# A change to a kernel

A Trainium2 kernel in Tile for eight cores. Each change is traced through the code before it is run; then its result is given, and at the end why.

## The inputs

From the reference program:

~~~python
D_MODEL = 1024
BATCH = 1
SEQ = 1024
DEPTH = 1
D_PLE = 256
RET_HEAD_DIM = 128
RET_WIDTH = D_MODEL // 2
RET_HEADS = RET_WIDTH // RET_HEAD_DIM
RET_CHUNK = 128
RWKV_HEAD_DIM = 64
RWKV_WIDTH = D_MODEL - RET_WIDTH
RWKV_HEADS = RWKV_WIDTH // RWKV_HEAD_DIM
DECAY_LORA = 64
AAA_LORA = 64
GATE_LORA = 128
D_FF = ((8 * D_MODEL + 3 * 256 - 1) // (3 * 256)) * 256
RET_COLS = 4 * RET_WIDTH
RWKV_COLS = 3 * RWKV_WIDTH + DECAY_LORA + AAA_LORA + GATE_LORA
IN_COLS = RET_COLS + RWKV_COLS
NORM_EPS = 1e-6
RET_GN_EPS = 1e-5
RWKV_GN_EPS = 64e-5
kernel_name = "hybrid_retention_rwkv7_parallel_heads"
_first_inputs = setup_float32
_narrow_inputs = setup_float32
~~~

The reference program's inputs, by name, type and shape, before any split over the cores:

~~~text
x: bfloat16 [1, 1024, 1024]
p: bfloat16 [1, 1, 1024, 256]
norm_mix_w: bfloat16 [1, 1024]
w_in: bfloat16 [1, 1024, 3840]
ret_norm_w: bfloat16 [1, 512]
rw_mu: bfloat16 [1, 1792]
rw_w0: bfloat16 [1, 512]
rw_w2: bfloat16 [1, 64, 512]
rw_a0: bfloat16 [1, 512]
rw_a2: bfloat16 [1, 64, 512]
rw_g2: bfloat16 [1, 128, 512]
rw_k_k: bfloat16 [1, 512]
rw_k_a: bfloat16 [1, 512]
rw_r_k: bfloat16 [1, 8, 64]
rw_ln_w: bfloat16 [1, 512]
rw_ln_b: bfloat16 [1, 512]
w_o: bfloat16 [1, 1024, 1024]
norm_ffn_w: bfloat16 [1, 1024]
w_gate: bfloat16 [1, 1024, 2816]
w_up: bfloat16 [1, 1024, 2816]
w_down: bfloat16 [1, 2816, 1024]
norm_ple_w: bfloat16 [1, 1024]
w_ple_gate: bfloat16 [1, 1024, 1024]
w_ple_up: bfloat16 [1, 256, 1024]
final_norm_w: bfloat16 [1024]
~~~

## The kernel

This version passes the check below. Parts that the changes do not touch are left out, as marked.

~~~python
from contextlib import ExitStack
import numpy as np
import ml_dtypes
import concourse.bass as bass
from concourse import mybir
from concourse.libnrt import PhysicalAddress
from concourse.replica_groups import get_dma_mask_from_physical, logical_to_physical_core_id
BF = mybir.dt.bfloat16
F32 = mybir.dt.float32
ALU = mybir.AluOpType
ACT = mybir.ActivationFunctionType
ALL8 = ("core_a", "core_b", "hbm")
GROUPS = [list(range(8))]
LC = 0.5 * float(np.exp(-0.5))
# ... lines 15 to 28 left out
def _constants():
    bf = ml_dtypes.bfloat16
    i = np.arange(128)
    ident = np.eye(128, dtype=np.float32)
# ... lines 33 to 35 left out
    lt = (i[:, None] < i[None, :]).astype(np.float32)
    le = (i[:, None] <= i[None, :]).astype(np.float32)
# ... lines 38 to 50 left out
    ph = np.repeat(ang.astype(np.float32), 2)[:, None].astype(np.float64) * pos[None, :]
    trig = np.concatenate([np.cos(ph), np.sin(ph)], axis=1).astype(bf)
    lg = np.log(1.0 - 2.0 ** (-5.0 - np.arange(4)))
    rmask = np.stack([le * np.exp(-l * (i[:, None] + 1.0)) for l in lg]).astype(bf)
    rcol = np.stack(
# ... lines 56 to 58 left out
def kernel(tc, ins, outs):
    nc = tc.nc
    out = outs[0]
    V, S, G, PE, SP = nc.vector, nc.scalar, nc.gpsimd, nc.tensor, nc.sync
    pid = nc.partition_id()
# ... lines 64 to 68 left out
    def mm(o, l, r, start=True, stop=True, skip=False):
        return PE.matmul(o, lhsT=l, rhs=r, start=start, stop=stop, skip_group_check=skip)
# ... lines 71 to 84 left out
    with wpool as wp, pool as kp, ExitStack() as wu_stack, tc.psum_pool(name="ps1", bufs=1) as pp:
# ... lines 86 to 97 left out
        mhalf = kp.tile([128, 8], F32, name="mhalf")
        eps = kp.tile([128, 4], F32, name="eps")
        fnw = kp.tile([128, 1024], BF, name="fnw")
        ident = pack[:, 0:128]
        rotm = pack[:, 128:256]
        lt = pack[:, 256:384]
        le = pack[:, 384:512]
# ... lines 105 to 113 left out
        with tc.sbuf_pool(name="p1", bufs=1) as p1, ExitStack() as pm_stack:
# ... lines 115 to 118 left out
            wq = pm.tile([128, 8, 128], BF, name="wq")
# ... lines 120 to 123 left out
            rmask = p1.tile([128, 128], BF, name="rmask")
            rcol = p1.tile([128, 3], F32, name="rcol")
# ... lines 126 to 130 left out
            lnb = p1.tile([128, 64], BF, name="lnb")
            rnw = p1.tile([128, 512], BF, name="rnw")
# ... lines 133 to 159 left out
            late(
                va[4:5, :].rearrange("o (h f) -> o h f", h=2),
                mu[0:1024].rearrange("(o s w) -> o s w", o=1, s=2)[:, :, bass.ds(pid * 64, 64)],
            )
            late(va[5:6, :].rearrange("o (h f) -> o h f", h=2), dup(ins["rw_k_k"][0:1, :]))
            late(twice(0), dup(mu[bass.ds(1024 + pid * 64, 64)].rearrange("(o p) -> o p", o=1)))
            late(twice(1), dup(ins["rw_k_a"][0:1, :]))
            late(twice(2), dup(ins["rw_r_k"][0, 0:1, :]))
            wdma(w3[:, :, 64:128], win[:, :, bass.ds(3072 + pid * 64, 64)], 1)
            wdma(w3[:, :, 0:64], win[:, :, bass.ds(1024 + pid * 64, 64)])
            wdma(wk[:], win[:, :, bass.ds(512 + (pid // 2) * 128, 128)])
            wdma(wq[:], win[:, :, bass.ds((pid // 2) * 128, 128)])
# ... lines 172 to 175 left out
            wdma(rmask[:], rmask_d[bass.ds(pid // 2, 1), :, :].rearrange("o p f -> (o p) f"))
            wdma(rcol[:], rcol_d[bass.ds(pid // 2, 1), :, :].rearrange("o p f -> (o p) f"))
            wdma(rnw[:], ins["ret_norm_w"][0:1, :].partition_broadcast(128))
            wdma(lnw[:], ins["rw_ln_w"][0:1, :].partition_broadcast(128))
            wdma(lnb[:], ins["rw_ln_b"][0:1, :].partition_broadcast(128))
# ... lines 181 to 187 left out
            wur = ins["w_up"][0].rearrange("(k p) f -> p k f", p=128)
            def wload(dst, src):
                for f0 in range(0, 2816, 512):
                    fn = min(512, 2816 - f0)
                    for k in range(0, 8, 4):
                        wdma(dst[:, k : k + 4, f0 : f0 + fn], src[:, k : k + 4, f0 : f0 + fn])
            wload(wg, wgr)
            wdma(fnw[:], ins["final_norm_w"].rearrange("(o d) -> o d", o=1).partition_broadcast(128))
            if True:
                def bank(n, b, dt=F32, w=512):
                    return pp.tile([128, w], dt, name=n, tag=f"b{b}", bufs=1)
                class Two:
                    def __init__(self, n, b):
                        self.t = [bank(f"{n}_{h}", b + h) for h in range(2)]
                    def __getitem__(self, idx):
                        p, f = idx
                        h = f.start // 512
                        return self.t[h][p, f.start - 512 * h : f.stop - 512 * h]
                ALLP = slice(0, 128)
                xnA = pm.tile([128, 9, 8, 128], BF, name="xnA")
                V.memset(xnA[:, 0, :, 127:128], 0.0)
                lrA = pm.tile([128, 9, 128], BF, name="lrA")
                V.memset(lrA[:, 0, 127:128], 0.0)
                V.tensor_scalar(st[:, 1:2], st[:, 0:1], 1.0 / 1024, 1e-6, op0=ALU.mult, op1=ALU.add)
                G.tensor_tensor(st[:, 2:3], st[:, 1:2], mhalf[:, 0:1], op=ALU.pow)
# ... lines 213 to 215 left out
                PE.transpose(pnm[:, 0:8], nmr[:], ident[0:8, 0:8])
                V.tensor_copy(vecf[:, 16:24], pnm[:, 0:8])
                pt = bank("ptx", 0, BF, 1024)
                for k in range(8):
                    PE.transpose(pt[:, k * 128 : (k + 1) * 128], xn[:, k * 128 : (k + 1) * 128], ident)
# ... lines 221 to 223 left out
                for z in range(2):
                    K = slice(4 * z, 4 * z + 4)
                    V.tensor_tensor(
                        xnO[:, K],
                        pt[:, 512 * z : 512 * z + 512].rearrange("p (k t) -> p k t", k=4),
                        vecf[:, 16 + 4 * z : 20 + 4 * z].unsqueeze(2).broadcast_to([128, 4, 128]),
# ... lines 230 to 234 left out
                with tc.collective(replica_groups=GROUPS, shared_outs=[xnA[:, 1:9], lrA[:, 1:9]], sems=3) as cc:
                    inc0 = cc.remote_dma_broadcast_einops(xnA[:, 1:9, 0:4], xnO[:, 0:4], remote_sem=cc.sems[0], repeat="R p k t -> S p R k t")
                    inc1 = cc.remote_dma_broadcast_einops(lrA[:, 1:9], lrO[:], remote_sem=cc.sems[1], repeat="R p t -> S p R t")
                    inc2 = cc.remote_dma_broadcast_einops(xnA[:, 1:9, 4:8], xnO[:, 4:8], remote_sem=cc.sems[2], repeat="R p k t -> S p R k t")
                    cc.wait_inc(cc.sems[0], inc0, acquire=[xnA[:, 1:9, 0:4]])
                    cc.wait_inc(cc.sems[1], inc1, acquire=[lrA[:, 1:9]])
                    cc.wait_inc(cc.sems[2], inc2, acquire=[xnA[:, 1:9, 4:8]])
                gw = p1.tile([128, 512], BF, name="gw")
# ... lines 243 to 246 left out
                S.activation(gth[:], psg[:], ACT.Tanh, scale=0.5)
                S.copy(gw[:], psg[:])
                G.tensor_scalar(gth[:], gth[:], 0.5, 0.5, op0=ALU.mult, op1=ALU.add)
                G.tensor_tensor(gw[:], gw[:], gth[:], op=ALU.mult)
                pva = bank("pva", 3, BF, 40)
                PE.transpose(pva[:, 0:6], va[:], ident[0:6, 0:6])
                om = p1.tile([128, 10], F32, name="om")
                V.tensor_scalar(om[:, 1:3], pva[:, 0:2], -1.0, 1.0, op0=ALU.mult, op1=ALU.add)
                V.tensor_copy(vecf[:, 1:3], pva[:, 0:2])
                V.tensor_scalar(om[:, 4:6], pva[:, 2:4], 0.5, None, op0=ALU.mult)
                V.tensor_scalar(om[:, 0:1], pva[:, 4:5], -1.0, 1.0, op0=ALU.mult, op1=ALU.add)
                V.tensor_copy(vecf[:, 0:1], pva[:, 4:5])
                V.tensor_scalar(om[:, 6:7], pva[:, 5:6], -1.0, None, op0=ALU.mult)
                rkw = p1.tile([128, 2], BF, name="rkw")
                def columns():
                    pvr = bank("pvr", 1, BF, 40)
                    PE.transpose(pvr[:, 0:3], vr[0:3, :], ident[0:3, 0:3])
                    V.tensor_copy(vecf[:, 3:4], pvr[:, 0:1])
                    V.tensor_copy(vecf[:, 7:9], pvr[:, 1:3])
                    V.tensor_scalar(om[:, 3:4], vecf[:, 3:4], -1.0, 1.0, op0=ALU.mult, op1=ALU.add)
                    V.tensor_scalar(om[:, 7:8], vecf[:, 7:8], 0.5, None, op0=ALU.mult)
                    V.tensor_scalar(om[:, 8:9], vecf[:, 7:8], -0.5, 1.0, op0=ALU.mult, op1=ALU.add)
                    V.tensor_scalar(rkw[:], half, vecf[:, 8:9], None, op0=ALU.mult)
                prevc = p1.tile([128, 8], BF, name="prevc")
# ... lines 271 to 274 left out
                def proj_one(dst, w, h, k):
                    mm(
                        dst[:].rearrange("p (r t) -> p r t", r=4),
                        w[:, k, 0:128],
                        xnA[:, 1 + 4 * h : 5 + 4 * h, k, :],
# ... lines 280 to 300 left out
                kn, sq, at, am, bt, m_, kt, rt, rkk = (wt(n) for n in ("kn", "sq", "at", "am", "bt", "m_", "kt", "rt", "rkk"))
# ... lines 302 to 305 left out
                vtok = p1.tile([128, 8, 128], BF, name="vtok")
# ... lines 307 to 316 left out
                def q_proj(nm, w, h, k):
                    if k == 0:
                        psqk[h] = bank(f"ps{nm}{h}", h)
                        if h == 0:
                            raw[nm] = pm.tile([128, 1024], BF, name="raw" + nm, tag="rp", bufs=5)
                    proj_one(psqk[h], w, h, k)
                    if k == 7:
                        S.copy(raw[nm][:, h * 512 : h * 512 + 512], psqk[h][:])
                def products(nm, E):
                    rc = pm.tile([128, 1024], BF, name="rc" + nm, tag="rp", bufs=5)
                    rs2 = pm.tile([128, 1024], BF, name="rs" + nm, tag="rp", bufs=5)
                    E.tensor_tensor(rc[:], raw[nm][:], trig[:, 0:1024], op=ALU.mult)
                    E.tensor_tensor(rs2[:], raw[nm][:], trig[:, 1024:2048], op=ALU.mult)
                    rot[nm] = (rc, rs2)
                def v_tok():
                    pv = bank("pv", 5, BF, 1024)
                    for c in range(8):
# ... lines 334 to 340 stand in the diff
                        mm(psd[:, 0:1], w5g[:, k, :], prevc[:, k : k + 1], start=(k == 0), stop=(k == 7))
                    S.activation(gd[:], psd[:, 1:129], ACT.Copy, scale=om[:, 2:3])
                    V.scalar_tensor_tensor(gd[:], psd[:, 0:128], vecf[:, 2:3], gd[:], op0=ALU.mult, op1=ALU.add)
# ... lines 344 to 351 stand in the diff
                        mm(psm[ALLP, c * 128 : (c + 1) * 128], lh[H, T], rh[H, T])
                    dst = p1.tile([128, 8, 128], BF, name=nm + "T", tag="m_" + nm, bufs=1)
# ... lines 354 to 360 stand in the diff
                            G.tensor_tensor(dst[:, G4], dst[:, G4], mb, op=ALU.mult)
                    mats[nm] = dst
                def low_block(X21):
                    p21 = bank("p21", 5, BF)
                    for c in range(8):
                        PE.transpose(p21[0:64, c * 64 : c * 64 + 64], X21[P2, c, :], ident[P2, P2])
                    XT12 = c64("XT12", "XT12", 1)
                    G.tensor_copy(XT12[P2], idc[P2].unsqueeze(1).broadcast_to([64, 8, 64]))
                    S.copy(XT12[0:64].rearrange("p c t -> p (c t)"), p21[0:64, :])
                    mats["XT12"] = XT12
                def w_keys():
                    pta = bank("pta", 5, BF)
                    for j in range(4):
                        PE.transpose(pta[:, j * 128 : (j + 1) * 128], at[:, j * 128 : (j + 1) * 128], ident)
                    V.tensor_tensor(
                        Wa[:, :, 0:64].rearrange("p (g j) f -> p g j f", g=2),
                        pta[:].rearrange("p (j g f) -> p g j f", j=4, g=2),
                        n2[:].unsqueeze(3).broadcast_to([128, 2, 4, 64]),
                        op=ALU.mult,
                    )
                def w_values():
                    psq = bank("psq0", 5)
# ... lines 383 to 390 stand in the diff
                    S.copy(tk[:].rearrange("p j f -> p (j f)"), ptt[:])
                    mats[nm] = tk
                def where(c):
                    g, j = divmod(c, 4)
                    return slice(64 * g, 64 * g + 64), j * 128
                def block_mm(dst, lh, rh, start=True):
                    for c in range(8):
                        for b in range(2):
                            B = slice(64 * b, 64 * b + 64)
                            mm(dst[B, c * 64 : c * 64 + 64], lh[B, c, :], rh[B, c, :], start=start, skip=not start)
                ps4 = [bank(f"ps4{h}", 2 + h) for h in range(2)]
                t4 = [f32("t4r"), f32("t4k")]
                lrf = lrA[:].rearrange("p r t -> p (r t)")
                def shift5(h):
                    C = slice(h * 512, (h + 1) * 512)
                    V.tensor_scalar(t5[:, C], lrf[:, 128 + 512 * h : 640 + 512 * h], om[:, 1:2], None, op0=ALU.mult)
                    V.tensor_scalar(h5[:, C], lrf[:, 127 + 512 * h : 639 + 512 * h], vecf[:, 1:2], None, op0=ALU.mult)
                    V.tensor_tensor(h5[:, C], h5[:, C], t5[:, C], op=ALU.add)
                    S.activation(h5[0:64, C], h5[0:64, C], ACT.Tanh)
                def scale4(s, h):
                    P, H = slice(64 * s, 64 * s + 64), slice(64 * h, 64 * h + 64)
                    S.activation(t4[s][H, :], ps4[h][P, :], ACT.Copy, scale=om[P, 0:1])
                def shift4(s, h):
                    P, H = slice(64 * s, 64 * s + 64), slice(64 * h, 64 * h + 64)
# ... lines 415 to 417 left out
                    else:
                        V.scalar_tensor_tensor(hh[H, 0:1], ps4[0][P, 511:512], vecf[P, 0:1], t4[s][H, 0:1], op0=ALU.mult, op1=ALU.add)
                    V.scalar_tensor_tensor(hh[H, 1:512], ps4[h][P, 0:511], vecf[P, 0:1], t4[s][H, 1:512], op0=ALU.mult, op1=ALU.add)
                def lora(h):
                    H = slice(64 * h, 64 * h + 64)
# ... lines 423 to 435 left out
                S.activation(thz[:], psz[:], ACT.Tanh, scale=0.5, bias=om[:, 4:5])
                S.activation(ta[:], psa[:], ACT.Tanh, scale=0.5, bias=om[:, 5:6])
                G.tensor_scalar(am[:], ta[:], -0.5, -0.5, op0=ALU.mult, op1=ALU.add)
                gcum, gc, ngp = f32("gcum"), f32("gc"), f32("ngp")
                gv = gcum[:].rearrange("p (j t) -> p j t", j=4)
                cmid = p1.tile([128, 5], F32, name="cmid")
                V.tensor_tensor_scan(gcum[:], thz[:], onesf[:].broadcast_to([128, 512]), 0.0, op0=ALU.add, op1=ALU.add)
                V.tensor_copy(cmid[:, 0:4].unsqueeze(2), gv[:, :, 63:64])
                V.tensor_tensor(gc[:].rearrange("p (j t) -> p j t", j=4), gv, cmid[:, 0:4].unsqueeze(2).broadcast_to([128, 4, 128]), op=ALU.subtract)
                G.tensor_tensor(ngp[:], thz[:], gc[:], op=ALU.subtract)
# ... lines 446 to 448 left out
                S.activation(Gi[:], gc[:], ACT.Exp, scale=LC)
                shift4(1, 1)
                S.activation(Gp[:], ngp[:], ACT.Exp, scale=LC, bias=eps[:, 3:4])
                S.activation(sq[:], k_[:], ACT.Square, scale=om[:, 6:7])
                V.tensor_tensor(am[:], am[:], Gi[:], op=ALU.mult)
                V.tensor_scalar(kn[:], k_[:], om[:, 6:7], None, op0=ALU.mult)
                V.tensor_tensor(bt[:], kn[:], am[:], op=ALU.mult)
                V.tensor_tensor(at[:], kn[:], Gp[:], op=ALU.mult)
                scale4(0, 0)
                scale4(0, 1)
                S.activation(Gf[:], gc[:], ACT.Exp, scale=-LC)
# ... lines 460 to 463 left out
                G.tensor_scalar(m_[:], ta[:], om[:, 7:8], om[:, 8:9], op0=ALU.mult, op1=ALU.add)
                G.tensor_tensor(k2[:], k_[:], m_[:], op=ALU.mult)
                G.tensor_tensor(kt[:], k2[:], Gi[:], op=ALU.mult)
                k_items = [lambda h=h, k=k: q_proj("k", wk, h, k) for h in range(2) for k in range(8)]
                q_items = [lambda h=h, k=k: q_proj("q", wq, h, k) for h in range(1) for k in range(8)]
# ... lines 469 to 474 left out
                V.reciprocal(n2[:], n2[:])
                n2c = n2[:].rearrange("p h j -> p (h j)")
                n2b = n2c.unsqueeze(2).broadcast_to([128, 8, 64])
                V.tensor_tensor(M2[:], gtc.unsqueeze(1).broadcast_to([128, 8, 64]), n2b, op=ALU.mult)
                P2 = slice(64, 128)
                X = c64("x0", "X")
                psx = [bank(f"psx{g}", 4 + g) for g in range(2)]
                for g in range(2):
                    for c in range(4 * g, 4 * g + 4):
                        H, t0 = where(c)
                        for b in range(2):
                            T = slice(t0 + 64 * b, t0 + 64 * b + 64)
                            mm(psx[g][64 * b : 64 * b + 64, (c % 4) * 64 : (c % 4) * 64 + 64], at[H, T], bt[H, T])
                for g in range(2):
                    G4 = slice(4 * g, 4 * g + 4)
                    V.tensor_tensor(X[:, G4], psx[g][:, 0:256].rearrange("p (c t) -> p c t", c=4), M2[:, G4], op=ALU.mult)
                fil(8)
                pxt = bank("pxt", 5, BF)
                for c in range(8):
                    for b in range(2):
                        B = slice(64 * b, 64 * b + 64)
                        PE.transpose(pxt[B, c * 64 : c * 64 + 64], X[B, c, :], ident[B, B])
                XT = c64("xt0", "XT")
                S.copy(flat(XT), pxt[:])
                for h in range(2):
                    C = slice(h * 512, h * 512 + 512)
                    S.activation(t3[64:128, C], ps3[h][64:128, :], ACT.Copy, scale=om[64:128, 3:4])
                    S.activation(vsh[64:128, C], ps3[h][64:128, :], ACT.Copy, scale=vecf[64:128, 3:4])
                    S.copy(vT[0:64, C], ps3[h][0:64, :])
                G.tensor_copy(vT[64:128, 0:1], t3[64:128, 0:1])
                G.tensor_tensor(vT[64:128, 1:1024], vsh[64:128, 0:1023], t3[64:128, 1:1024], op=ALU.add)
# ... lines 506 to 508 left out
                V.tensor_tensor(TT[:], XT[:], idc.unsqueeze(1).broadcast_to([128, 8, 64]), op=ALU.add)
                fil(3)
                psX, psXT = bank("psX", 2), bank("psXT", 3)
                psT = bank("psT", 4)
                for lev in range(1, 6):
                    block_mm(psX, XT, X)
                    Xn = c64(f"x{lev}", "X")
                    V.tensor_copy(flat(Xn), psX[:])
                    if lev < 5:
                        block_mm(psXT, X, XT)
                        XTn = c64(f"xt{lev}", "XT")
                        S.copy(flat(XTn), psXT[:])
                        XT = XTn
                    X = Xn
                    if lev == 1:
                        mm(psT[:], ident, flat(TT), skip=True)
                        fil(2)
                        w_keys()
# ... lines 527 to 537 stand in the diff
                        for c in range(8):
                            H, t0 = where(c)
                            mm(ps21[c // 4][P2, (c % 4) * 64 : (c % 4) * 64 + 64], at[H, t0 + 64 : t0 + 128], bt[H, t0 : t0 + 64])
                        for g in range(2):
                            G4 = slice(4 * g, 4 * g + 4)
                            V.tensor_tensor(X21[P2, G4], ps21[g][P2, :].rearrange("p (c t) -> p c t", c=4), n2b[P2, G4], op=ALU.mult)
                        V.tensor_tensor(rt[:], r_[:], Gf[:], op=ALU.mult)
                        G.tensor_tensor(rkk[:], r_[:], k2[:], op=ALU.mult)
                        fil(2)
                        w_values()
# ... lines 548 to 572 stand in the diff
                rktok = p1.tile([128, 8, 128], BF, name="rktok")
# ... lines 574 to 591 stand in the diff
                def ret_update():
                    psU = bank("psU", 4)
# ... lines 594 to 630 stand in the diff
                    ptp = bank("ptp", 4, BF, 256)
                    for k in range(2):
                        PE.transpose(ptp[:, k * 128 : (k + 1) * 128], po[:, k * 128 : (k + 1) * 128], ident)
                    S.copy(pT[:], ptp[:])
                    psu = Two("psu", 0)
                    for h in range(2):
                        for k in range(2):
                            mm(psu.t[h][:], pT[:, k * 128 : (k + 1) * 128], wpu[:, k, h * 512 : (h + 1) * 512], start=(k == 0), stop=(k == 1))
                    for h in range(2):
                        S.copy(up[:, h * 512 : h * 512 + 512], psu.t[h][:])
                W = Wa
                R2 = p1.tile([128, 8, 128], BF, name="R2", tag="m_ak", bufs=1)
                L1, L2 = slice(0, 64), slice(64, 128)
                pw = Two("pw", 2)
# ... lines 645 to 708 stand in the diff
                    V.tensor_scalar(Sc[:], psS[0:64, (c - 1) * 64 : c * 64], ph[0:64, c - 1 : c], None, op0=ALU.mult)
                    if c < 7:
# ... lines 711 to 764 stand in the diff
                    cc.wait_inc(cc.sems[0], inc, acquire=[yw[:]])
                rwkv_gate()
                pvn = bank("pvn", 3, BF, 40)
                PE.transpose(pvn[:, 0:19], vr[:], ident[0:19, 0:19])
                S.copy(vecf[:, 24:40], pvn[:, 3:19])
                ple_up()
                yv = yra[:].rearrange("p (n e) f -> p n (e f)", n=4)
                mr = p1.tile([128, 512], BF, name="mr", tag="s_kt", bufs=1)
                mvr = p1.tile([128, 4, 2], F32, name="mvr")
                for n in range(4):
                    bs = p1.tile([128, 6], F32, name=f"br{n}", tag="br", bufs=4)
# ... lines 776 to 783 stand in the diff
                pmr = bank("pmr", 5, BF)
                for n in range(4):
                    PE.transpose(pmr[:, n * 128 : (n + 1) * 128], mr[:, n * 128 : (n + 1) * 128], ident)
                S.copy(mixT[0][:].rearrange("p n t -> p (n t)"), pmr[:])
                px = [bank(f"px{b}", 6 + b) for b in range(2)]
                def pxs(f):
                    return px[f // 4][:, (f % 4) * 128 : (f % 4) * 128 + 128]
                for f in range(8):
                    mm(pxs(f), xo[:, f * 128 : (f + 1) * 128], ident, start=(f % 4 == 0), skip=True)
                def w_out(ks):
                    for k in ks:
                        for f in range(8):
                            mm(pxs(f), wo[:, k, f * 128 : (f + 1) * 128], mixT[k // 4][:, k % 4, :], start=False, skip=True)
                w_out(range(2))
                mw = p1.tile([128, 512], BF, name="mw", tag="s_bt", bufs=1)
                V.tensor_tensor(mw[:], yw[:].rearrange("p r f -> p (r f)"), gsb[:], op=ALU.mult)
                pmw = bank("pmw", 4, BF)
                for n in range(4):
                    PE.transpose(pmw[:, n * 128 : (n + 1) * 128], mw[:, n * 128 : (n + 1) * 128], ident)
                V.tensor_copy(mixT[1][:].rearrange("p n t -> p (n t)"), pmw[:])
                w_out(range(2, 4))
                manual.close()
        with tc.sbuf_pool(name="p2", bufs=1, reuse_waits="tile") as p2:
# ... lines 807 to 815 left out
            def norm_scaled(name, c0):
                t = p2.tile([128, 8, 128], BF, name=name)
                s = p2.tile([128, 8, 128], BF, name=name + "sq", tag="sq", bufs=1)
                for b in range(2):
                    B = slice(4 * b, 4 * b + 4)
                    V.tensor_tensor(t[:, B, :], px[b][:].rearrange("p (f t) -> p f t", f=4), vecf[:, c0 + 4 * b : c0 + 4 * b + 4].unsqueeze(2).broadcast_to([128, 4, 128]), op=ALU.mult)
# ... lines 822 to 824 left out
            pss = bank("pssum", 4, F32, 128)
            for k in range(8):
                mm(pss[:], ones[:], sf[:, k, :], start=(k == 0), stop=(k == 7))
            rF = p2.tile([128, 128], F32, name="rF")
            S.activation(rF[:], pss[:], ACT.Sqrt, scale=1.0 / 1024, bias=eps[:, 0:1])
            V.reciprocal(rF[:], rF[:])
            hT = [p2.tile([128, 4, 128], BF, name=f"hT{i}") for i in range(6)]
            def down(k):
                for f in range(8):
                    mm(pxs(f), wdn[:, k, f * 128 : (f + 1) * 128], hT[k // 4][:, k % 4, :], start=False, skip=True)
            prev = []
            for f0 in range(0, 22, 4):
                nb = min(4, 22 - f0)
                z = 2 * ((f0 // 4) % 2)
                pg, pu = (bank(f"{n}{f0}", z + i)[:].rearrange("p (b t) -> p b t", b=4) for i, n in enumerate(("pg", "pu")))
                for dst, w in ((pg, wg), (pu, wu_box[0])):
                    for b in range(nb):
                        for k in range(8):
                            mm(dst[:, b, :], w[:, k, (f0 + b) * 128 : (f0 + b + 1) * 128], xf[:, k, :], start=(k == 0), stop=(k == 7))
                rb = rF[:].unsqueeze(1).broadcast_to([128, nb, 128])
# ... lines 845 to 847 left out
                V.tensor_tensor(tg[:, 0:nb], pg[:, 0:nb], rb, op=ALU.mult)
                S.activation(sg[:, 0:nb], tg[:, 0:nb], ACT.Silu)
                V.tensor_tensor(tu[:, 0:nb], pu[:, 0:nb], rb, op=ALU.mult)
                V.tensor_tensor(hT[f0 // 4][:, 0:nb], tu[:, 0:nb], sg[:, 0:nb], op=ALU.mult)
                for k in prev:
                    down(k)
                prev = list(range(f0, f0 + nb))
# ... lines 855 to 858 left out
            for b in range(2):
                S.copy(x2b[:, 4 * b : 4 * b + 4, :].rearrange("p f t -> p (f t)"), px[b][:])
# ... lines 861 to 864 left out
            V.tensor_scalar(rr2[:, 0:1], pcol[:, 0:1], 1.0 / 1024, 1e-6, op0=ALU.mult, op1=ALU.add)
            G.tensor_tensor(rr2[:, 1:2], rr2[:, 0:1], mhalf[:, 0:1], op=ALU.pow)
            V.tensor_scalar(rr2[:, 2:3], rr2[:, 1:2], 0.5, None, op0=ALU.mult)
            ptx = bank("ptx2", 5, BF, 1024)
            for k in range(8):
                PE.transpose(ptx[:, k * 128 : (k + 1) * 128], x2b[:, k, :], ident)
# ... lines 871 to 873 left out
            for h in range(2):
                C = slice(h * 512, (h + 1) * 512)
                pg = pgp[h][:]
                for k in range(8):
                    mm(pg, xp[:, k, :], wpg[:, k, C], start=(k == 0), stop=(k == 7))
                th = p2.tile([128, 512], BF, name=f"th{h}", tag="th", bufs=2)
                S.activation(th[:], pg, ACT.Tanh, scale=rr2[:, 2:3])
                V.tensor_scalar(th[:], th[:], 0.5, 0.5, op0=ALU.mult, op1=ALU.add)
                V.tensor_tensor(th[:], th[:], up[:, C], op=ALU.mult)
                V.tensor_tensor(x3[:, C], ptx[:, C], th[:], op=ALU.add)
                S.activation(th[:], x3[:, C], ACT.Square, accum_out=s3[:, h : h + 1])
            V.tensor_tensor(s3[:, 0:1], s3[:, 0:1], s3[:, 1:2], op=ALU.add)
            V.tensor_scalar(s3[:, 0:1], s3[:, 0:1], 1.0 / 1024, 1e-6, op0=ALU.mult, op1=ALU.add)
            G.tensor_tensor(s3[:, 1:2], s3[:, 0:1], mhalf[:, 0:1], op=ALU.pow)
# ... lines 888 to 891 left out
            with tc.collective(replica_groups=GROUPS, shared_outs=[wo[:]], sems=1) as cc:
                for arm in tc.SwitchCoreId([mybir.EngineType.Pool]):
# ... lines 894 to 896 left out
                    if rank:
                        mask = get_dma_mask_from_physical(arm.pa.phys, root)
                        cc.remote_dma(wv[:, rank, :], yo[:], remote_sem=cc.sems[0], pid=rpa.pnc, routing_id=rpa.rid, dma_engine_mask=mask)
# ... lines 900 to 908 left out
~~~

## The check

Each version is built for the chip and then run in the instruction-level simulator with its race detector on. The run must end, and the outputs must be finite and agree with the reference within bounds. A version can fail by a data race, a semaphore race, a deadlock, NaN or inf, wrong values, a read of memory that it has not written, or a refusal by the build. The simulator fills memory that was never written with NaN and refuses most reads of bytes that still belong to an earlier tile. Tile gives a tile its slot at its first write; tiles of one tag take their slots in the order in which the code first writes them, while other ready work may be reordered; a deadlock over slots is found when the kernel is built. The race detector takes semaphore waits and drains, with what follows from them, as order. Queue order serves between TensorE's matmuls and transposes, except in the row-tile case below; on another engine it does not order a compute instruction's write after an earlier compute instruction's read, whatever the distance. It also counts as data races, when nothing orders them, two engines on one PSUM bank and 32-partition quadrant, reads included; two matmuls from different row tiles of one tiling mode into one bank and quadrant; and two Pool instructions in which different Q7 cores both read or both write the same 16 partitions, the cores being counted from each operand's start partition. A wait on an engine's compute instruction covers its earlier compute instructions. Most reads of SBUF or PSUM bytes last written under another tensor's name are refused, padding included.

## Change 1, to the kernel above

~~~diff
--- before.py
+++ after.py
@@ -334,7 +334,7 @@
                         PE.transpose(pv[:, c * 128 : (c + 1) * 128], vT[:, c * 128 : (c + 1) * 128], ident)
                     S.copy(flat(vtok), pv[:])
                 def gd_gate():
-                    psd = bank("psd", 4, F32, 132)
+                    psd = bank("psd", 7, F32, 132)
                     for k in range(8):
                         mm(psd[:, 1:129], w5g[:, k, :], xnO[:, k, :], start=(k == 0), stop=(k == 7))
                     for k in range(8):
@@ -344,8 +344,8 @@
                     S.activation(gd[:], gd[:], ACT.Tanh, scale=0.5)
                     V.tensor_scalar(gdb[:], gd[:], 0.5, 0.5, op0=ALU.mult, op1=ALU.add)
                 mats = {}
-                def masked(nm, lh, rh, mask):
-                    psm = Two("psm" + nm, 6)
+                def masked(nm, lh, rh, mask, b):
+                    psm = Two("psm" + nm, b)
                     for c in range(8):
                         H, t0 = where(c)
                         T = slice(t0, t0 + 128)
@@ -354,7 +354,7 @@
                     for g in range(2):
                         G4 = slice(4 * g, 4 * g + 4)
                         mb = mask.unsqueeze(1).broadcast_to([128, 4, 128])
-                        if nm == "ak":
+                        if nm != "rb":
                             V.tensor_tensor(dst[:, G4], psm.t[g][:].rearrange("p (c t) -> p c t", c=4), mb, op=ALU.mult)
                         else:
                             S.copy(dst[:, G4].rearrange("p c t -> p (c t)"), psm.t[g][:])
@@ -383,8 +383,8 @@
                     for c in range(8):
                         mm(psq[:, c * 64 : (c + 1) * 64], mats["ak"][:, c, :], vtok[:, c, 64:128])
                     V.tensor_tensor(Wa[:, :, 64:128], psq[:].rearrange("p (c f) -> p c f", c=8), n2b, op=ALU.mult)
-                def tokens(nm, src):
-                    ptt = bank("pt" + nm, 5, BF)
+                def tokens(nm, src, b):
+                    ptt = bank("pt" + nm, b, BF)
                     for j in range(4):
                         PE.transpose(ptt[:, j * 128 : (j + 1) * 128], src[:, j * 128 : (j + 1) * 128], ident)
                     tk = p1.tile([128, 4, 128], BF, name=nm)
@@ -527,11 +527,13 @@
                         fil(1)
                     elif lev == 2:
                         products("k", G)
+                        tokens("bk", bt, 5)
                         fil(3)
                     elif lev == 3:
-                        masked("ak", kt, at, lt)
+                        masked("ak", kt, at, lt, 6)
                         v_tok()
                         fil(2)
+                        tokens("kk", kt, 5)
                     elif lev == 4:
                         X21 = c64("X21", "X21", 1)
                         ps21 = [bank(f"ps21{g}", 6 + g, F32, 256) for g in range(2)]
@@ -548,25 +550,10 @@
                     else:
                         fil(len(queue))
                         low_block(X21)
-                        masked("rb", bt, rt, le)
-                        tokens("bk", bt)
                     block_mm(psT, X, TT, start=False)
                     TT = c64(f"tt{lev}", "TT")
                     (V.tensor_copy if lev % 2 else S.copy)(flat(TT), psT[:])
-                masked("rk", kt, rt, le)
-                rkT = mats["rk"]
-                G.tensor_tensor(gw[:], gw[:], rnw[:], op=ALU.mult)
-                XT12 = mats["XT12"]
-                V.tensor_copy(prevc[:].unsqueeze(1), xnA[:, bass.ds(pid, 1), :, 127])
-                rbT, btok = mats["rb"], mats["bk"]
-                ph = p1.tile([64, 12], F32, name="ph")
-                V.tensor_tensor(ph[0:64, 0:3], cmid[0:64, 1:4], cmid[0:64, 0:3], op=ALU.subtract)
-                V.tensor_tensor(ph[0:64, 8:9], gcum[0:64, 511:512], cmid[0:64, 3:4], op=ALU.subtract)
-                V.tensor_copy(ph[0:64, 9:10], cmid[64:128, 0:1])
-                V.tensor_tensor(ph[0:64, 3:4], ph[0:64, 8:9], ph[0:64, 9:10], op=ALU.add)
-                V.tensor_tensor(ph[0:64, 4:7], cmid[64:128, 1:4], cmid[64:128, 0:3], op=ALU.subtract)
-                S.activation(ph[0:64, 0:7], ph[0:64, 0:7], ACT.Exp, scale=-LC)
-                qk = {}
+                qk = {n: p1.tile([128, 1024], BF, name="rr" + n) for n in ("k", "q")}
                 wu_box = []
                 yra = p1.tile([128, 8, 64], BF, name="yra")
                 yr = p1.tile([128, 8, 64], BF, name="yr", tag="s_Gi", bufs=1)
@@ -574,18 +561,15 @@
                 Rf = p1.tile([128, 8, 64], F32, name="Rf", tag="f", bufs=6)
                 Rb = p1.tile([128, 8, 64], BF, name="Rb", tag="s_Gp", bufs=1)
                 sm = p1.tile([128, 8, 128], BF, name="sm", tag="m_ak", bufs=1)
-                def rope(nm, sc):
+                def rope_half(nm, sc, h, b):
                     rc, rs2 = rot[nm]
-                    rr = p1.tile([128, 1024], BF, name="rr" + nm)
-                    pr = Two("pr" + nm, 0)
-                    for h in range(2):
-                        T = slice(h * 512, (h + 1) * 512)
-                        mm(pr.t[h][:], ident, rc[:, T], stop=False)
-                        mm(pr.t[h][:], rotm, rs2[:, T], start=False)
-                        S.activation(rr[:, T], pr.t[h][:], ACT.Copy, scale=sc)
-                    qk[nm] = rr
-                def ret_tokens():
-                    pk = bank("pk", 4, BF, 1024)
+                    T = slice(h * 512, (h + 1) * 512)
+                    pr = bank(f"pr{nm}{h}", b)
+                    mm(pr[:], ident, rc[:, T], stop=False)
+                    mm(pr[:], rotm, rs2[:, T], start=False)
+                    S.activation(qk[nm][:, T], pr[:], ACT.Copy, scale=sc)
+                def ret_tokens(b):
+                    pk = bank("pk", b, BF, 1024)
                     for c in range(8):
                         PE.transpose(pk[:, c * 128 : (c + 1) * 128], qk["k"][:, c * 128 : (c + 1) * 128], ident)
                     S.activation(flat(rktok), pk[:], ACT.Copy, scale=rcol[:, 0:1])
@@ -594,37 +578,34 @@
                     for c in range(7):
                         mm(psU[:, c * 64 : (c + 1) * 64], rktok[:, c, :], vtok[:, c, 0:64])
                     return psU
-                def ret_state(psU, cs):
-                    for c in cs:
-                        if c == 0:
-                            V.tensor_copy(Rf[:, 1, :], psU[:, 0:64])
-                        else:
-                            V.scalar_tensor_tensor(Rf[:, c + 1, :], Rf[:, c, :], rcol[:, 2:3], psU[:, c * 64 : (c + 1) * 64], op0=ALU.mult, op1=ALU.add)
-                def ret_scores():
-                    pss = Two("pss", 0)
-                    for c in range(8):
-                        C = slice(c * 128, (c + 1) * 128)
-                        mm(pss[ALLP, C], qk["k"][:, C], qk["q"][:, C])
-                    return pss
-                def ret_mask(pss, g):
+                def ret_state(c):
+                    if c == 0:
+                        V.tensor_copy(Rf[:, 1, :], psU[:, 0:64])
+                    else:
+                        V.scalar_tensor_tensor(Rf[:, c + 1, :], Rf[:, c, :], rcol[:, 2:3], psU[:, c * 64 : (c + 1) * 64], op0=ALU.mult, op1=ALU.add)
+                def ret_scores(g):
+                    pss = bank(f"pss{g}", g)
+                    for j in range(4):
+                        C = slice((4 * g + j) * 128, (4 * g + j + 1) * 128)
+                        mm(pss[:, j * 128 : (j + 1) * 128], qk["k"][:, C], qk["q"][:, C])
                     G4 = slice(4 * g, 4 * g + 4)
-                    V.tensor_tensor(
-                        sm[:, G4], pss.t[g][:].rearrange("p (j t) -> p j t", j=4), rmask[:].unsqueeze(1).broadcast_to([128, 4, 128]), op=ALU.mult
-                    )
+                    S.copy(sm[:, G4].rearrange("p c t -> p (c t)"), pss[:])
+                    G.tensor_tensor(sm[:, G4], sm[:, G4], rmask[:].unsqueeze(1).broadcast_to([128, 4, 128]), op=ALU.mult)
                 def ret_out():
-                    psR = bank("psR", 5)
+                    psR = bank("psR", 6)
                     for c in range(8):
                         O = slice(c * 64, (c + 1) * 64)
                         mm(psR[:, O], sm[:, c, :], vtok[:, c, 0:64], stop=(c == 0))
                         if c > 0:
                             mm(psR[:, O], qk["q"][:, c * 128 : (c + 1) * 128], Rb[:, c, :], start=False)
                     S.activation(flat(yr), psR[:], ACT.Copy, scale=rcol[:, 1:2])
+                def ret_exchange():
                     with tc.collective(replica_groups=GROUPS, shared_outs=[yra[:]], sems=1) as cc:
                         inc = cc.remote_dma_broadcast_einops(yra[:], yr[:], remote_sem=cc.sems[0], rearrange="R p S f -> S p R f")
                         cc.wait_inc(cc.sems[0], inc, acquire=[yra[:]])
                 pT = p1.tile([128, 256], BF, name="pT")
                 def rwkv_gate():
-                    psg2 = bank("psg2", 5)
+                    psg2 = bank("psg2", 4)
                     mm(psg2[:], gdb[:], g2[:])
                     S.copy(gsb[:], psg2[:])
                 def ple_up():
@@ -645,64 +626,82 @@
                 def split_copy(dst, src, P):
                     V.tensor_copy(dst[P, 0:4, :].rearrange("p c f -> p (c f)"), src[P, 0:512])
                     S.copy(dst[P, 4:8, :].rearrange("p c f -> p (c f)"), src[P, 512:1024])
+                ph = p1.tile([64, 12], F32, name="ph")
+                V.tensor_tensor(ph[0:64, 0:3], cmid[0:64, 1:4], cmid[0:64, 0:3], op=ALU.subtract)
+                V.tensor_tensor(ph[0:64, 8:9], gcum[0:64, 511:512], cmid[0:64, 3:4], op=ALU.subtract)
+                V.tensor_copy(ph[0:64, 9:10], cmid[64:128, 0:1])
+                V.tensor_tensor(ph[0:64, 3:4], ph[0:64, 8:9], ph[0:64, 9:10], op=ALU.add)
+                V.tensor_tensor(ph[0:64, 4:7], cmid[64:128, 1:4], cmid[64:128, 0:3], op=ALU.subtract)
+                S.activation(ph[0:64, 0:7], ph[0:64, 0:7], ACT.Exp, scale=-LC)
+                XT12, btok, ktok = mats["XT12"], mats["bk"], mats["kk"]
+                masked("rb", bt, rt, le, 6)
+                rbT = mats["rb"]
                 for c in range(8):
                     mm(pw[L1, c * 128 : (c + 1) * 128], TT[L1, c, :], W[L1, c, :])
-                for k in range(8):
-                    q_proj("q", wq, 1, k)
                 split_copy(W, pw, L1)
-                pw2 = Two("pw2", 6)
+                rope_half("k", 128.0**-0.5, 0, 0)
+                rope_half("k", 128.0**-0.5, 1, 1)
+                G.tensor_tensor(gw[:], gw[:], rnw[:], op=ALU.mult)
+                pw2 = Two("pw2", 4)
                 for c in range(8):
                     mm(pw2[L2, c * 128 : (c + 1) * 128], XT12[:, c, :], W[:, c, :])
-                rope("k", 128.0**-0.5)
                 split_copy(R2, pw2, L2)
-                products("q", V)
-                tokens("kk", kt)
-                ktok = mats["kk"]
-                ret_tokens()
+                for k in range(4):
+                    q_proj("q", wq, 1, k)
                 for c in range(8):
                     mm(pw[L2, c * 128 : (c + 1) * 128], TT[L2, c, :], R2[L2, c, :])
                 split_copy(W, pw, L2)
-                rope("q", 1.0)
-                pm_stack.close()
-                wup = wu_stack.enter_context(tc.sbuf_pool(name="wupool", bufs=1, side="right", reuse_waits="tile"))
-                wu = wup.tile([128, 8, 2816], BF, name="wu")
-                wload(wu, wur)
-                wu_box.append(wu)
+                for k in range(4, 8):
+                    q_proj("q", wq, 1, k)
+                V.tensor_copy(prevc[:].unsqueeze(1), xnA[:, bass.ds(pid, 1), :, 127])
                 HT = p1.tile([64, 8, 128], BF, name="HT")
                 MT = p1.tile([64, 8, 64], BF, name="MT", tag="s_Gf", bufs=1)
+                mv = p1.tile([128, 8, 2], F32, name="mv")
+                ysb = p1.tile([128, 8, 64], BF, name="ysb", tag="s_am", bufs=1)
+                rs = p1.tile([128, 8], F32, name="rs")
+                nb = p1.tile([128, 8], F32, name="nb")
+                bv = p1.tile([128, 8, 64], BF, name="bv", tag="s_ta", bufs=1)
+                sb = p1.tile([128, 2, 4], F32, name="sb")
                 psM = bank("psM", 5)
                 for c in range(8):
                     g, j = divmod(c, 4)
                     mm(psM[0:64, c * 64 : (c + 1) * 64], W[:, c, 0:64], btok[:, j, 64 * g : 64 * g + 64], stop=False)
                     mm(psM[0:64, c * 64 : (c + 1) * 64], sel0, sel0, start=False)
                 V.tensor_copy(MT[:].rearrange("p c f -> p (c f)"), psM[0:64, :])
-                psS, psY = bank("psS", 2), bank("psY", 3)
+                psS = bank("psS", 2)
+                psY = {}
+                def ys(c):
+                    return psY[c // 4][:, (c % 4) * 64 : (c % 4) * 64 + 64]
                 for c in range(8):
                     g, j = divmod(c, 4)
                     O = slice(c * 64, (c + 1) * 64)
                     mm(psS[0:64, O], btok[:, j, 64 * g : 64 * g + 64], W[:, c, 64:128], start=(c == 0), skip=True)
                     mm(psS[0:64, O], ktok[:, j, 64 * g : 64 * g + 64], vtok[:, c, 64:128], start=False, skip=True)
                 psH = Two("psH", 6)
-                for g in range(2):
+                def h_out(g):
                     mm(psH.t[g][0:64, :], sel1 if g else sel0, rt[:], skip=True)
                     for c in range(4 * g, 4 * g + 4):
                         mm(psH[L1, c * 128 : (c + 1) * 128], W[:, c, 0:64], rbT[:, c, :], start=False, skip=True)
                     S.copy(HT[:, 4 * g : 4 * g + 4, :].rearrange("p j t -> p (j t)"), psH.t[g][0:64, :])
-                mv = p1.tile([128, 8, 2], F32, name="mv")
-                ysb = p1.tile([128, 8, 64], BF, name="ysb", tag="s_am", bufs=1)
-                rs = p1.tile([128, 8], F32, name="rs")
                 def stats(c):
                     bs = p1.tile([128, 6], F32, name=f"bs{c}", tag="bs", bufs=4)
-                    V.bn_stats(bs[:], psY[:, c * 64 : (c + 1) * 64])
+                    V.bn_stats(bs[:], ys(c))
                     V.bn_aggr(mv[:, c, :], bs[:])
+                def scales(g):
+                    Q = slice(4 * g, 4 * g + 4)
+                    V.tensor_scalar(nb[:, Q], mv[:, Q, 1], 64e-5, None, op0=ALU.add)
+                    G.tensor_tensor(rs[:, Q], nb[:, Q], mhalf[:, 0:4], op=ALU.pow)
                 def normalise(g):
                     Q = slice(4 * g, 4 * g + 4)
-                    S.activation(rs[:, Q], mv[:, Q, 1], ACT.Sqrt, bias=eps[:, 1:2])
-                    V.reciprocal(rs[:, Q], rs[:, Q])
+                    V.scalar_tensor_tensor(nb[:, Q], mv[:, Q, 0], -1.0, rs[:, Q], op0=ALU.mult, op1=ALU.mult)
                     for c in range(4 * g, 4 * g + 4):
-                        V.tensor_scalar(ysb[:, c, :], psY[:, c * 64 : (c + 1) * 64], mv[:, c, 0:1], rs[:, c : c + 1], op0=ALU.subtract, op1=ALU.mult)
+                        if c % 2:
+                            S.activation(ysb[:, c, :], ys(c), ACT.Identity, scale=rs[:, c : c + 1], bias=nb[:, c : c + 1])
+                        else:
+                            V.tensor_scalar(ysb[:, c, :], ys(c), mv[:, c, 0:1], rs[:, c : c + 1], op0=ALU.subtract, op1=ALU.mult)
                     V.tensor_tensor(ysb[:, Q], ysb[:, Q], lnw[:].unsqueeze(1).broadcast_to([128, 4, 64]), op=ALU.mult)
                     V.tensor_tensor(ysb[:, Q], ysb[:, Q], bv[:, Q], op=ALU.add)
+                states = {}
                 def step(c):
                     O = slice(c * 64, (c + 1) * 64)
                     Sc = p1.tile([64, 64], BF, name=f"S{c}", tag="Sc", bufs=7)
@@ -711,54 +710,69 @@
                         mm(psS[0:64, O], MT[:, c, :], Sc[:], start=False, skip=True)
                     states[c] = Sc
                 def y_own(c):
-                    O = slice(c * 64, (c + 1) * 64)
-                    mm(psY[:, O], rbT[:, c, :], W[:, c, 64:128], start=(c == 0), skip=True)
-                    mm(psY[:, O], rkT[:, c, :], vtok[:, c, 64:128], start=False, skip=True)
+                    mm(ys(c), rbT[:, c, :], W[:, c, 64:128], start=(c % 4 == 0), skip=True)
+                    mm(ys(c), rkT[:, c, :], vtok[:, c, 64:128], start=False, skip=True)
                 def y_state(c):
-                    mm(psY[:, c * 64 : (c + 1) * 64], HT[:, c, :], states[c][:], start=False, skip=True)
-                states = {}
+                    mm(ys(c), HT[:, c, :], states[c][:], start=False, skip=True)
+                masked("rk", kt, rt, le, 0)
+                rkT = mats["rk"]
+                ret_tokens(4)
+                h_out(0)
                 step(1)
+                products("q", V)
+                pm_stack.close()
+                wup = wu_stack.enter_context(tc.sbuf_pool(name="wupool", bufs=1, side="right", reuse_waits="tile"))
+                wu = wup.tile([128, 8, 2816], BF, name="wu")
+                wload(wu, wur)
+                wu_box.append(wu)
+                pn2 = bank("pn2", 5, F32, 16)
+                for j in range(4):
+                    mm(pn2[:, 2 * j : 2 * j + 2], rkk[:, j * 128 : (j + 1) * 128], rkw[:])
+                h_out(1)
+                step(2)
+                V.tensor_copy(sb[:], pn2[:, 0:8].rearrange("p (j h) -> p h j", h=2))
+                G.tensor_tensor(bv[:], vtok[:, :, 64:128], sb[:].rearrange("p h j -> p (h j)").unsqueeze(2).broadcast_to([128, 8, 64]), op=ALU.mult)
+                G.tensor_tensor(bv[:], bv[:], lnb[:].unsqueeze(1).broadcast_to([128, 8, 64]), op=ALU.add)
+                rope_half("q", 1.0, 0, 0)
+                rope_half("q", 1.0, 1, 1)
+                step(3)
+                psU = ret_update()
+                ret_state(0)
+                ret_state(1)
+                psY[0], psY[1] = bank("psY0", 3), bank("psY1", 5)
                 for c in range(0, 4):
                     y_own(c)
-                step(2)
+                step(4)
+                ret_state(2)
+                ret_state(3)
                 for c in range(4, 8):
                     y_own(c)
-                step(3)
-                psU = ret_update()
-                y_state(1)
-                y_state(2)
-                step(4)
-                ret_state(psU, range(0, 1))
-                stats(0)
-                pss = ret_scores()
-                y_state(3)
                 step(5)
-                ret_mask(pss, 0)
-                stats(1)
-                pn2 = bank("pn2", 5, F32, 16)
-                sb = p1.tile([128, 2, 4], F32, name="sb")
-                for j in range(4):
-                    mm(pn2[:, 2 * j : 2 * j + 2], rkk[:, j * 128 : (j + 1) * 128], rkw[:])
+                ret_state(4)
+                ret_state(5)
+                for c in range(1, 4):
+                    y_state(c)
+                ret_scores(0)
+                step(6)
+                ret_state(6)
+                S.copy(Rb[:, 1:8, :], Rf[:, 1:8, :])
+                for c in range(0, 4):
+                    stats(c)
+                scales(0)
                 y_state(4)
-                step(6)
-                ret_mask(pss, 1)
-                stats(2)
                 y_state(5)
                 step(7)
                 y_state(6)
                 y_state(7)
-                ret_state(psU, range(1, 7))
-                S.copy(Rb[:, 1:8, :], Rf[:, 1:8, :])
-                V.tensor_copy(sb[:], pn2[:, 0:8].rearrange("p (j h) -> p h j", h=2))
-                bv = p1.tile([128, 8, 64], BF, name="bv", tag="s_ta", bufs=1)
-                G.tensor_tensor(bv[:], vtok[:, :, 64:128], sb[:].rearrange("p h j -> p (h j)").unsqueeze(2).broadcast_to([128, 8, 64]), op=ALU.mult)
-                G.tensor_tensor(bv[:], bv[:], lnb[:].unsqueeze(1).broadcast_to([128, 8, 64]), op=ALU.add)
-                for c in range(3, 8):
+                ret_scores(1)
+                for c in range(4, 8):
                     stats(c)
+                scales(1)
+                normalise(0)
+                normalise(1)
                 ret_out()
                 gd_gate()
-                normalise(0)
-                normalise(1)
+                ret_exchange()
                 yw = p1.tile([128, 8, 64], BF, name="yw", tag="s_m_", bufs=1)
                 with tc.collective(replica_groups=GROUPS, shared_outs=[yw[:]], sems=1) as cc:
                     inc = cc.remote_dma_broadcast_einops(yw[:], ysb[:], remote_sem=cc.sems[0], rearrange="R p S f -> S p R f")
@@ -776,8 +790,8 @@
                     V.bn_stats(bs[:], yv[:, n, :])
                     V.bn_aggr(mvr[:, n, :], bs[:])
                 rsr = p1.tile([128, 4], F32, name="rsr")
-                S.activation(rsr[:], mvr[:, :, 1], ACT.Sqrt, bias=eps[:, 2:3])
-                V.reciprocal(rsr[:], rsr[:])
+                V.tensor_scalar(rsr[:], mvr[:, :, 1], 1e-5, None, op0=ALU.add)
+                G.tensor_tensor(rsr[:], rsr[:], mhalf[:, 0:4], op=ALU.pow)
                 for n in range(4):
                     V.tensor_scalar(mr[:, n * 128 : (n + 1) * 128], yv[:, n, :], mvr[:, n, 0:1], rsr[:, n : n + 1], op0=ALU.subtract, op1=ALU.mult)
                 V.tensor_tensor(mr[:], mr[:], gw[:], op=ALU.mult)
~~~

### Trace

1. The hunks, in the diff's order.
- `gd_gate`: psd moves from bank 4 to bank 7.
- `masked`: takes a bank argument, and every matrix except "rb" is multiplied on Vector.
- `tokens`: takes a bank. "bk" moves to level 2 and "kk" to level 3, both in bank 5.
- Level 5 loses masked "rb" and tokens "bk". The block after the loop moves down, and `qk` becomes two p1 tiles.
- `rope` becomes `rope_half`, one bank per half. `ret_state` takes one c. `ret_scores` takes g, with Scalar copy and Pool multiply. psR goes to bank 6, the exchange becomes its own function, and psg2 goes to bank 4.
- The main sequence is rewritten: pw2 in banks 4 and 5, psY split over banks 3 and 5, `h_out(g)`, `scales`, and a normalise shared by Vector and Scalar. `pm_stack.close()` and the load of `wu` move ahead of `rope_half("q", ...)`.
- rsr comes from a Pool pow.

2. Do the moved `tokens` read finished sources? `bt` and `kt` are both written before the level loop. Bank 5 goes pta (level 1), ptbk (2), pv and ptkk (3), psq0 (4), p21 (5), then pw2's second half. Each is copied out before the next first write, so each tag waits only on earlier work. Closed.

3. Banks 6 and 7: psmak, ps21, psmrb, then psH, followed by psR in 6 and psd in 7, then px. `masked("rb", bt, rt, le, 6)` follows level 4, where rt is written. psd is first written after `h_out(1)` has copied psH.t[1]. In psd the second group's `start` clears the bits of a group that is already complete; the Trainium skill's page on PSUM says only bits are cleared, so columns 1 to 128 keep their data. Closed.

4. Banks 0 and 1: `rope_half("k", ..., 0, 0)` and `(..., 1, 1)`, then psq1 in bank 1 over k = 0..7 with its copy at k == 7, then masked "rk" in 0 and 1. The two q halves then use banks 0 and 1, pss0 takes 0, pss1 takes 1, and psu comes last. Each q half waits for the Vector multiply of masked "rk" in its bank, which needs nothing later. No cycle.

5. Banks 2 and 3: pw is written for L1 and L2 and copied, then psS takes 2 and psY0 takes 3. Bank 4: psT, pw2_0, pk, psU, psg2, ptp, pmw. Bank 5: pw2_1, psM, pn2, psY1, pmr. pn2 is read by `V.tensor_copy(sb[:], ...)` before y_own(4) first writes psY1. Closed.

6. Does splitting psY disturb accumulation? y_own(0) starts bank 3 and y_own(4) starts bank 5 through `start=(c % 4 == 0)`. For c = 1..3 and 5..7 the bits are clear, so the first matmul overwrites and `rkT` adds. y_state(1..3) follows y_own(0..3), and y_state(4..7) follows y_own(4..7), after steps 1 to 7. stats(0..3) follows y_state(3), and stats(4..7) follows y_state(7). The sums are right.

7. Normalise: `nb` first holds variance + 64e-5, Pool's pow gives rs, then nb becomes -mean * rs. Odd c computes x*rs + nb and even c computes (x-mean)*rs, which agree. The Pool operands lie in SBUF. Vector and Scalar share a psY bank, and same-bank accesses within one tensor are serialised. The fill of mhalf columns 1..3 is left out; the printed lines show only column 0 in use. The later `nb = min(4, 22 - f0)` follows every call. Closed.

8. Retention: ret_state(0..6) writes Rf 1..7 before the copy to Rb, and psU is bound before the first call. Tag m_ak is first written in the order ak, R2, sm; R2's last read is the TT[L2] matmul, before sm. `V.tensor_copy(prevc...)` reads xnA, a pm tile, ahead of the close. Closed.

9. Tag "rp", five slots: raw k, rc k, rs k, raw q, rc q, rs q. The sixth takes a slot that products("k") and the k rope free. No cycle.

10. Who still reads pm tiles after `pm_stack.close()`? `products` makes `rc = pm.tile([128, 1024], ...)` and `rs2` likewise, and `rot[nm] = (rc, rs2)`. The old order was products("q"), rope("q"), then the close. The new order is `products("q", V)`, `pm_stack.close()`, `wu = wup.tile([128, 8, 2816], ...)`, `wload(wu, wur)`, pn2, `h_out(1)`, `step(2)`, and only then `rope_half("q", 1.0, 0, 0)`. That call issues `mm(pr[:], ident, rc[:, T], stop=False)` and `mm(pr[:], rotm, rs2[:, T], start=False)`. Four matmuls therefore read pm tiles after their pool has been handed on.

11. Does wu cover those bytes? wu takes 8 * 2816 * 2 = 45056 bytes per partition. The pm tiles that show include xnA at 18432, lrA at 2304, wq at 2048 and rp at 5 * 2048 = 10240. pm's side is on a line left out, but wu enters only once pm is closed, on `side="right"` with `reuse_waits="tile"`. That points to the same region, larger than the visible sum.

12. What orders the wu DMA against the late reads? Its wait can come from accesses of the old tiles known when the pool ended: products' Vector writes of rc and rs2, the projections and prevc. The rope reads are traced afterwards under another tensor's name, so no overlap with wu ties them to the DMA. The DMA is issued from another queue, and no printed semaphore stands between its write and PE's read. If the release gathered every accessor, later ones included, the DMA would wait and all would be sound; the printed lines do not settle that. With the wait taken at the close, the pair is unordered whichever lands first. A late read may also find wu's bytes, which would be refused as another tensor's.

13. Weighing: the bank moves, the accumulation and the statistics hold. The one serious fault is the read of rc and rs2 for "q" after pm is closed and wu is loading into its space. An unordered DMA write against TensorE reads is the likeliest first report. A refused read of foreign bytes, or a builder complaint about a released tile, comes next. A pass would need the release to wait for the late reads.

Verdict before the run: it fails with a data race (chance of passing: 30 in 100).

### Result

The version passed the check.

## Why change 1 passed

A near version was refused by the build:

~~~text
AssertionError: tensor_scalar on nc.gpsimd: op0=add and op1=pow must each be one of bypass, add, subtract, mult, max, min, is_equal, is_gt, is_ge, is_le, is_lt, the Pool engine's TENSOR_SCALAR op set (neuron-cc: NCC_IXCG966 "Instruction engine check failed (Pool)"; a bit-vector op pair is a Vector-engine-only form there, NCC_IBIR766). not_equal and the bit-vector ops run on nc.vector.tensor_scalar; divide, pow, mod and abs_max on neither engine's tensor_scalar
~~~

From that version to this one:

~~~diff
--- before.py
+++ after.py
@@ -690,5 +690,6 @@
                 def scales(g):
                     Q = slice(4 * g, 4 * g + 4)
-                    G.tensor_scalar(rs[:, Q], mv[:, Q, 1], 64e-5, -0.5, op0=ALU.add, op1=ALU.pow)
+                    V.tensor_scalar(nb[:, Q], mv[:, Q, 1], 64e-5, None, op0=ALU.add)
+                    G.tensor_tensor(rs[:, Q], nb[:, Q], mhalf[:, 0:4], op=ALU.pow)
                 def normalise(g):
                     Q = slice(4 * g, 4 * g + 4)
@@ -790,5 +791,6 @@
                     V.bn_aggr(mvr[:, n, :], bs[:])
                 rsr = p1.tile([128, 4], F32, name="rsr")
-                G.tensor_scalar(rsr[:], mvr[:, :, 1], 1e-5, -0.5, op0=ALU.add, op1=ALU.pow)
+                V.tensor_scalar(rsr[:], mvr[:, :, 1], 1e-5, None, op0=ALU.add)
+                G.tensor_tensor(rsr[:], rsr[:], mhalf[:, 0:4], op=ALU.pow)
                 for n in range(4):
                     V.tensor_scalar(mr[:, n * 128 : (n + 1) * 128], yv[:, n, :], mvr[:, n, 0:1], rsr[:, n : n + 1], op0=ALU.subtract, op1=ALU.mult)
~~~

The place most easily broken is the Pool power that replaces the Scalar square root and Vector reciprocal. The deciding rule comes from the near version's message: `pow` is in "neither engine's tensor_scalar", and Pool's `tensor_scalar` set holds only bypass, add, subtract, mult, max, min and five comparisons. That version fused add and power in `G.tensor_scalar(rs[:, Q], mv[:, Q, 1], 64e-5, -0.5, op0=ALU.add, op1=ALU.pow)`, with a like line for `rsr`, and the build refused it.

Here the add is `V.tensor_scalar(nb[:, Q], mv[:, Q, 1], 64e-5, None, op0=ALU.add)` and the power is `G.tensor_tensor(rs[:, Q], nb[:, Q], mhalf[:, 0:4], op=ALU.pow)`, the form that already stands in `G.tensor_tensor(st[:, 2:3], st[:, 1:2], mhalf[:, 0:1], op=ALU.pow)`. Both inputs have four columns and lie in SBUF, which the Trainium skill's PSUM page demands of GpSimd. `mhalf` has eight columns; its fill is left out, and the pass shows that columns 0 to 3 serve.

The order of close, `wload(wu, wur)` and `rope_half("q", 1.0, 0, 0)` also passed. The likely cover is that Tile makes each tile's release depend on all its accessors; no run isolates this.

On a chip. No chip run of this version is shown, and a pass in the simulator leaves that open.

The trace in hindsight. Step 12 went wrong. It assumed that the wait is taken "when the pool ended", so that matmuls reading `rc` and `rs2` after `pm_stack.close()` escape it. Instructions are traced first and scheduled on leaving the context, and a release depends on all accessors of its tile; with `reuse_waits="tile"` on the wu pool, that made the opposite reading the better one. Step 12 named that reading, and step 13 ranked it lower without grounds.

Step 7 passed over the real legality question: it noted that the operands lie in SBUF and did not set the `pow` form beside the setup's identical `G.tensor_tensor`.

Step 9 holds: six tiles share five slots, and the freeing reads are those of raw k by products and of rc and rs by the k rope. Step 6 is loose on "after steps 1 to 7": `y_state(1)` stands after `step(5)` and `y_state(4)` after `step(6)`.

To carry over. When a square root and reciprocal move to a Pool power, check that the operation belongs to that instruction's set on that engine, not just that the operands are legal. When reads follow a pool's close under Tile, establish whether the release counts every accessor before calling them unordered.
